# A change to a kernel

A Trainium2 kernel in raw Bass. Each change is traced through the code before it is run; then its result is given, and at the end why.

## The inputs

From the reference program:

~~~python
D_MODEL = 1024
BATCH = 1
SEQ = 256
DEPTH = 1
N_MIXERS = 2
EPS = 1e-6
ATT_Q_HEADS = 16
ATT_KV_HEADS = 4
ATT_GROUP = ATT_Q_HEADS // ATT_KV_HEADS
ATT_HEAD_DIM = 64
WINDOW = 128
ATT_BLOCK = 128
REL_BUCKETS = 32
REL_MAX_DIST = 128
RET_HEADS = 4
RET_QK_DIM = D_MODEL // RET_HEADS
RET_V_DIM = 2 * RET_QK_DIM
RET_CHUNK = 128
ROPE_BASE = 10000.0
FFN_HIDDEN = -(-8 * D_MODEL // (3 * 256)) * 256
DEPTH_2 = 2
GRID_W = 64
CTX_LEN = 256
LN_EPS = 1e-5
HEAD_DIM = 64
N_HEADS_A = D_MODEL // (2 * HEAD_DIM)
V_DIM = 2 * HEAD_DIM
QK_W = N_HEADS_A * 2 * HEAD_DIM
V_W = N_HEADS_A * V_DIM
ATTN_OUT = V_W
ATTN_SCALE = HEAD_DIM ** -0.5
Q_BLOCK = 128
ROPE_AXIS_PAIRS = HEAD_DIM // 4
CHUNK = 128
SGU_GROUPS = 4
SGU_W = D_MODEL // 2
SGU_GC = SGU_W // SGU_GROUPS
AB_IN = 2 * QK_W + V_W + 2 * SGU_W
AB_OUT = ATTN_OUT + SGU_W
AB_SPLITS = [QK_W, 2 * QK_W, 2 * QK_W + V_W, 2 * QK_W + V_W + SGU_W]
POOL_WINDOWS = (2, 4, 8, 16)
N_POOL_GROUPS = len(POOL_WINDOWS)
P_HEADS = 8
def setup_inputs(seed=0):
    out = dict(first_inputs(seed))
    for name, value in second_inputs(seed + 1).items():
        if name != "x":
            out[name + "_2"] = value
    return out
def setup_inputs(seed=0):
    import zlib
    import numpy as np
    out = dict(_drawn_inputs(seed))
    spreads = {}
    factors = {'att_sink': 64.0,
     'mix_norm_pre': 3.535,
     'mix_norm_post': 2.702,
     'ffn_norm_post': 3.246,
     'ada_b_2': 2.995,
     'diff_lam_2': 5.476,
     'diff_norm_g_2': 23.652,
     'sgu_ln_g_2': 22.225,
     'sgu_ln_b_2': 45.488,
     'sgu_b_2': 7.431,
     'pool_scale_2': 4.878}
    for name, (base, spread) in spreads.items():
        noise = np.random.default_rng([zlib.crc32(name.encode()), seed]).standard_normal(out[name].shape)
        drawn = base * np.exp(spread * noise) if base else spread * noise
        out[name] = __import__('jax').numpy.asarray(drawn.astype(out[name].dtype))
    for name, factor in factors.items():
        out[name] = (out[name] * factor).astype(out[name].dtype)
    return out
~~~

## The kernel

This version passes the check below. Parts that the changes do not touch are left out, as marked.

~~~python
from contextlib import ExitStack
import numpy as np
import concourse.bass as bass
from concourse import mybir
F32 = mybir.dt.float32
F32R = mybir.dt.float32r
U32 = mybir.dt.uint32
I32 = mybir.dt.int32
ALU = mybir.AluOpType
ACT = mybir.ActivationFunctionType
X = mybir.AxisListType.X
D = 1024
EPS = 1e-6
LN_EPS = 1e-5
ALPHA = 4.0 ** 0.25
HID = 2816
NEG = -1e30
QKV, WO, FI, FO, IN, AO, END = 0, 6, 10, 32, 43, 59, 65
QKV_ORDER = [0, 1, 4, 5, 2, 3]
WIN_ORDER = [0, 4, 8, 1, 5, 9, 2, 6, 10, 3, 7, 11, 14, 15, 12, 13]
AO_ORDER = [0, 1, 2, 4, 5, 3]
MOD_SLICE = [0, 1, 2, 3, 3, 4, 5, 6, 7, 8]
RING = list(range(2, 11)) + [13, 14, 15]
class Once:
    def __init__(self, e):
        self.e, self.seen = e, {}
    def wait_ge(self, sem, value):
        if self.seen.get(id(sem), 0) < value:
            self.e.wait_ge(sem, value)
            self.seen[id(sem)] = value
def vada(m):
    return m + 1 + min(max(m - 23, 0), 8)
def quarters(n):
    return 8 if IN <= n < AO and 4 <= WIN_ORDER[n - IN] < 12 else 4
def make_plan():
    plan = []
    P = lambda *t: plan.append(t)
    turn = [0]
    def bank(rot):
        turn[0] += 1
        return rot[turn[0] % len(rot)]
    def ada(*ms):
        for m in ms:
            P("lda", m)
            P("ada", m)
    def gemm(n, *banks):
        for q in range(quarters(n)):
            P("gq", n, q, *banks)
    def split(n):
        P("split", n, 0)
        P("split", n, 1)
    def mod(s, b):
        P("modp", s, b)
        P("mod", s, b)
    def xt(i, c, b):
        P("xp", i, c, b)
        P("xt", i, c, b)
        if c:
            P("xl", i, c - 1)
        if c == 7:
            P("xl", i, c)
    def row(w, h, b):
        if h == 0:
            P("rowv", w)
        else:
            P("rowp", w, h - 1, b)
            P("rowa", w, h - 1, b)
# ... lines 68 to 175 left out
            split(n + 2)
    ada(42)
    P("rms", 3)
    P("addn", 1)
    P("ring3")
    P("ldctx")
    P("lam")
    P("gn8")
    for c in range(8):
        xt(2, c, 4 + c % 4)
    split(IN + 1)
    def products():
        group, rope, pend = 0, 0, None
        for i in range(16):
            n, tile = IN + i, WIN_ORDER[i]
            for q in range(quarters(n)):
                b = 6 + group % 2
                P("gq", n, q, b)
                if q in (2, 5) and pend is not None:
                    P("rope2", *pend)
                    pend = None
                if q == 3:
                    P("evac", n, b, rope)
                    if tile < 8:
                        pend = (rope, tile)
                        rope += 1
                    group += 1
                elif q == 7:
                    P("evc", n, b)
                    group += 1
                if q == quarters(n) - 1:
                    P("ldw", n + 2)
                    split(n + 2)
                yield
    steps = iter(range(43, 72))
    mods = {47: 6, 55: 7, 63: 8, 71: 9}
    due = []
    def step(b):
        while due:
            mod(due.pop(), b)
        m = next(steps, None)
        if m is not None:
            ada(m)
            if m in mods:
                due.append(mods[m])
    g = products()
    for k in range(20):
        if k < 8:
            xt(3, k, k % 4)
        if k % 5 == 4:
            step(5)
        next(g)
    for n in range(16):
        for k in range(5):
            if k == 0:
                P("ds", n)
            elif k == 1 and n:
                P("dt", n - 1)
            elif k == 2 and n:
                P("do", n - 1)
                if n % 4 == 0:
                    P("hs", n // 4 - 1)
            elif k == 3:
                P("dn", n)
                if n >= 4 and n % 4 == 1:
                    P("hs2", n // 4 - 1)
            elif k == 4 and n >= 4 and n % 4 in (2, 3):
                h = 2 * (n // 4 - 1) + n % 4 - 2
                P("xp", 4, h, 4)
                P("xt", 4, h, 4)
                P("xl", 4, h)
            if k == 1 or k == 4 and n < 12 and n % 2:
                step(5)
            if n >= 14 and k == 3:
                P("gn", n - 14)
            if n in (6, 7, 8) and k == 2:
                row(2, n - 6, 5)
            if k or n < 12:
                next(g)
    for _ in g:
        pass
    P("gn", 2)
    P("gn", 3)
    def part(i):
        n = AO + i
        for q in range(4):
            P("gq", n, q)
            yield
        if i < 4:
            P("ldw", n + 2)
            split(n + 2)
    g = part(0)
    P("dt", 15)
    next(g)
    P("gate", 0, 1)
    next(g)
    P("do", 15)
    P("hs", 3)
    next(g)
    P("gate", 1, 0)
    next(g)
    next(g, None)
    P("hs2", 3)
    g = part(1)
    next(g)
    P("gate", 2, 1)
    next(g)
    P("gate", 3, 0)
    next(g)
    P("xp", 4, 6, 2)
    P("xt", 4, 6, 2)
    P("xl", 4, 6)
    next(g)
    P("xp", 4, 7, 3)
    P("xt", 4, 7, 3)
    P("xl", 4, 7)
    next(g, None)
    for w in (3, 4, 5):
        P("rowv", w)
        step(2)
        g = part(w - 1)
        next(g)
        row(w, 1, 0)
        next(g)
        row(w, 2, 1)
        for _ in g:
            pass
    step(2)
    P("fold", 0)
    P("sc", 0)
    for _ in part(5):
        pass
    high = (4, 5, 6)
    ready = set()
    def route(ly, t, h):
        P("rt", ly, t, h, 0)
        yield
        yield
        for piece in range(1, 6):
            P("rt", ly, t, h, piece)
            if piece == 5:
                ready.add((ly, t, h))
            yield
# ... lines 319 to 322 left out
        def chunk(i, lo, hi):
            b = bank(high)
            if hi - lo == 256:
                for k in (0, 4):
                    P("pq", ly, s4, i, lo, hi, k, k + 4, b)
                    yield
            else:
                P("pq", ly, s4, i, lo, hi, 0, 8, b)
            P("pqe", ly, s4, i, lo, hi, b)
            yield
# ... lines 333 to 351 left out
    def rowsteps(w, b):
        P("rowv", w)
        yield
        for q in range(2):
            P("rowp", w, q, b)
            yield
            P("rowa", w, q, b)
            yield
    def between(ly):
        for t in range(2):
            P("x", 2 * (2 * ly) + t)
            yield
        if ly == 0:
            P("cols")
            yield
            for w in (6, 7, 8):
                yield from rowsteps(w, 3)
        else:
            yield from rowsteps(9, 3)
        P("ldr", 2 * ly + 1)
    def others(ly):
        for s4 in range(4):
            yield from keys_part(ly, s4)
            yield from route(ly, 0, 2 * s4 + 1)
        yield from between(ly)
        for h in range(8):
            for _ in route(ly, 1, h):
                yield
                yield
    def behind_peer(t):
        P("brn", t)
        yield
        yield
        yield
        for half in range(2):
            P("btp", t, half)
            yield
            P("bte", t, half)
        yield
        P("x", 2 + t)
        yield
    def pool_in(t, s2, b):
        for q in range(2):
            P("pi", t, s2, q, b)
            yield
            yield
        P("pie", t, s2, b)
    def experts(ly, t, g):
        for j in range(128):
            while (ly, t, j // 16) not in ready:
                next(g)
            n = 256 * ly + 128 * t + j
            P("ga", n)
            P("dot", n)
            P("tail", n)
            next(g, None)
    def rest(ly, g):
        yield from g
        if ly == 0:
            P("ldp", 0)
            P("ldp", 1)
            yield from behind_peer(0)
            yield from pool_in(0, 0, 4)
        else:
            P("frn", 0)
            yield
            P("x", 6)
            P("out", 0)
    for ly in range(2):
        P("rn", ly, 0)
        P("tt", ly, 0)
        P("rn", ly, 1)
        P("ldq", ly, 0)
        P("ldq", ly, 1)
        P("ldk", ly)
        g = others(ly)
        while not {(ly, 0, 0), (ly, "h")} <= ready:
# ... lines 429 to 432 left out
        for _ in g:
# ... lines 434 to 482 left out
    def __init__(self):
        self.n = 0
    def up(self):
        self.n += 1
        return self.n
NAME = {"xp": 3, "xt": 3, "mod": 2, "modp": 2, "gq": 3, "evac": 2, "rowp": 3, "rowa": 3, "pi": 4, "pie": 3, "band": 2, "grp": 2,
        "btp": 3, "bte": 3, "pqe": 5, "gate": 2}
class Places:
    def __init__(self, plan):
        self.at, count = {}, {}
        self.bank, self.ev, self.rs, self.rn = {}, {}, {}, {}
# ... lines 494 to 496 left out
        ev = rs = rn = tp = ta = tv = pq = 0
# ... lines 498 to 548 left out
                self.last_pq[a[0], a[1]] = pq
            if kind == "pqe":
                ly, s4, i, lo, hi, b = a
                for t in range(lo // 128, hi // 128):
                    self.pqe_for[ly, t, 2 * s4 + i // 2] = count[kind]
        w = {t: IN + i for i, t in enumerate(WIN_ORDER)}
        self.ev_g, self.ev_u = self.ev[w[15]], self.ev[w[13]]
        self.keys, self.values = [self.evc[w[4 + p]] for p in range(4)], [self.evc[w[8 + p]] for p in range(4)]
    def __call__(self, *name):
        return self.at[name]
    @staticmethod
    def on_dve(kind, t, half):
        return half == 1 and t == (0 if kind == "tt" else 1)
def build(nc, I, out):
    ctx = ExitStack()
    with ctx:
        BASE = 16512
        plan = make_plan()
        nth = Places(plan)
        where = tenants(plan)
        def at(name, kb, shape, dt=F32):
            return nc.alloc_sbuf_tensor_at(name, shape, dt, offset=BASE + int(kb * 1024))
        small_at = [52 * 1024]
        def sb(name, shape, dt=F32):
            n = 4 * int(np.prod(shape[1:]))
            o = small_at[0]
            small_at[0] += (n + 31) // 32 * 32
            assert small_at[0] <= 60 * 1024
            return nc.alloc_sbuf_tensor_at(name, shape, dt, offset=BASE + o)
        def sem(name):
            return ctx.enter_context(nc.semaphore(name))
        XS = at("XS", 0, [128, 2, D])
        H = at("H", 8, [128, 2, D])
        R = [at(f"R{i}", 16 + 4 * i, [128, D]) for i in range(6)]
        CP = at("CP", 40, [128, 912])
        ident, cosT, sinT = CP[:, 0:128], CP[:, 128:384], CP[:, 384:640]
        rotM, iota, flip = CP[:, 640:768], CP[:, 768:784], CP[:, 784:912]
        ACC = at("ACC", 44, [128, 2048])
        junk = at("junk", 60, [128, 1024])[:, :]
        XH, XL = at("XH", 64, [128, 8, 256], F32R), at("XL", 72, [128, 8, 256], F32R)
        WH = [at(f"WH{i}", 104 + 16 * i, [128, 2048], F32R) for i in range(2)]
        WL = [at(f"WL{i}", 112 + 16 * i, [128, 2048], F32R) for i in range(2)]
        XT = at("XT", 204, [128, 3, 256])
        QT, KT, VV = at("QT", 136, [128, 8, 256]), at("KT", 144, [128, 2, 256]), at("VV", 146, [128, 2, 256])
        BE = at("BE", 148, [128, 16, 384])
        Pb = [at(f"P{i}", kb, [128, 2, 256]) for i, kb in enumerate((172, 174, 176, 178, 202))]
        PTb = [at(f"PT{i}", 180 + 2 * i, [128, 4, 128]) for i in range(2)]
        ZB = at("ZB", 184, [128, 5, 16])
        AOH, AOL = at("AOH", 8, [128, 8, 256], F32R), at("AOL", 194, [128, 8, 256], F32R)
        tabk, relb, tabs = at("tabk", 186, [32, 1024]), at("relb", 190, [32, 16]), at("tabs", 191, [16, 512])
        GH, GL = at("GH", 136, [128, 22, 256], F32R), at("GL", 158, [128, 22, 256], F32R)
        SIL = [at(f"SIL{i}", 180 + 2 * i, [128, 512]) for i in range(3)]
        ACX = at("ACX", 190, [128, 2048])
        CH, CL = at("CH", 136, [128, 8, 256], F32R), at("CL", 144, [128, 8, 256], F32R)
        K2, V2, Q2 = at("K2", 152, [128, 8, 512]), at("V2", 168, [128, 4, D]), at("Q2", 184, [128, 8, 256])
        uT, gv = at("uT", 192, [128, 4, 256]), at("gv", 196, [128, 2, 512])
        RO = [at(f"RO{i}", 200 + 2 * i, [128, 512]) for i in range(2)]
        GSH, GSL = at("GSH", 136, [128, 4, 256], F32R), at("GSL", 140, [128, 4, 256], F32R)
        Eb = [at(f"E{i}", 24 + 2 * i, [128, 512]) for i in range(6)]
        aTb = [at(f"AT{i}", 36 + 2 * i, [128, 512]) for i in range(2)]
        OB = [at(f"OB{i}", 60 + 2 * i, [128, 4, 128]) for i in range(2)]
# ... lines 610 to 614 left out
        HT = at("HT", 64, [128, 8, 256])
        PQ, KK = at("PQ", 104, [128, 16, 256]), at("KK", 120, [128, 16, 128])
        SCR = at("SCR", 200, [128, 1280])
# ... lines 618 to 620 left out
        WS = [at(f"W{i}", 80 + 8 * i, [128, 2048]) for i in range(3)] + [
# ... lines 622 to 624 left out
        SM = at("SM", 200, [128, 3, 128])
        ones, one8 = sb("ones", [128, 128]), sb("one8", [128, 8])
        zero8, gn8 = sb("zero8", [128, 8]), sb("gn8", [128, 8])
        C1, C2, C3 = sb("C1", [128, 128]), sb("C2", [128, 128]), sb("C3", [128, 128])
        CS = sb("CS", [128, 24])
        MC = [sb(f"MC{i}", [128, 48]) for i in range(3)]
        MX = sb("MX", [128, 16])
        G1c, G2c, G2c2 = sb("G1c", [128, 16]), sb("G2c", [128, 8]), sb("G2c2", [128, 16])
        GN, tiny = sb("GN", [128, 1]), sb("tiny", [128, 1])
        SZ = sb("SZ", [128, 16])
        bs, mv = sb("bs", [128, 2, 2, 6]), sb("mv", [128, 2, 2])
        st = sb("st", [128, 64])
        SK = sb("SK", [128, 16])
        TV, TI, TF = sb("TV", [128, 2, 16]), sb("TI", [128, 2, 16], U32), sb("TF", [128, 2, 16])
        BV, BI = sb("BV", [128, 16]), sb("BI", [128, 16], U32)
        BA, BAf, IA = sb("BA", [128, 32], U32), sb("BAf", [128, 32]), sb("IA", [128, 48])
        EI = [sb(f"EI{i}", [128, 128], I32) for i in range(2)]
        GT = [sb(f"GT{i}", [128, 128]) for i in range(2)]
        DOT, CF, CG = sb("DOT", [128, 128]), sb("CF", [128, 128]), sb("CG", [128, 128])
        mg = sb("mg", [128, 2])
        lam = st[:, 16:17]
        PS = ctx.enter_context(nc.psum_tensor("PS", [128, 8, 512], F32))
        tab_d = nc.dram_tensor("rel_tab", [16, 512], F32, kind="Internal")
# ... lines 648 to 653 left out
        def small_src(name):
            a = I[name]
            if name in ("ln_g_2", "ln_b_2"):
                a = a[0, 1:2, :]
            if len(a.shape) == 1:
                return a.rearrange("(a b) -> a b", b=128)
            return a.rearrange("r (a b) -> (r a) b", b=128)
        def spread(src):
            return src.partition_broadcast(128).rearrange("p a n -> p (a n)")
        def yb(t):
            return PS[:, 4 + 2 * t:6 + 2 * t, :].rearrange("p a b -> p (a b)")
        def fb(t):
            return PS[:, 2 * t:2 * t + 2, :].rearrange("p a b -> p (a b)")
        def two(b):
            return PS[:, b, :].rearrange("p (c n) -> p c n", c=2)
        def chunk(x, i, t):
            return x[:, i, t * 128:(t + 1) * 128]
        def heads(ap):
            return ap.rearrange("p (a b) -> p a b", a=8)
# ... lines 673 to 698 left out
        def slot(*name):
            k, n, _ = where[name]
            return WS[k], d_gath[k] if name[0] == "ga" else d_slot[k], 16 * (n + 1)
        def vacated(name):
            kind, *a = name
            if kind == "ldw":
                return v_lo, 2 * a[0] + 2
            if kind == "lda":
                return v_ada, vada(a[0])
            if kind == "ldq":
                return p_pq, nth.last_pq[a[0], a[1] // 2]
            if kind == "ga":
                return p_dg, a[0] + 1
            if a[0] < 4:
                return p_pi, nth("pi", 1, a[0] // 2, a[0] % 2)
            if a[0] < 6:
                return (p_band, 8) if a[0] == 4 else (p_grp, 8)
            return p_po, 1
        def last_in(k):
            return [name for name, place in where.items() if place[0] == k][-1]
        y_free = [vacated(last_in(11)), vacated(last_in(12))]
        ROWS = [(MC[0][:, 16:24], R[0], R[1][:, :], 0.0), (MC[0][:, 40:48], R[1], junk, 0.0),
# ... lines 721 to 724 left out
        XTS = [(H, XH, XL, G1c, MC[0]), (H, XH, XL, G2c, MC[0][:, 24:32]), (XS, XH, XL, G1c, MC[1]),
# ... lines 726 to 739 left out
        def in_kind(n):
            t = WIN_ORDER[n - IN]
            return "q" if t < 4 else "k" if t < 8 else "v" if t < 12 else "u" if t < 14 else "g"
        def slab(w, r0, c0):
            return w[r0:r0 + 512, c0:c0 + 512].rearrange("(k p) n -> p k n", p=128)
        def by_k(ap, k):
            return ap[:, :].rearrange("p (k n) -> p k n", k=k)
        def arena(ly):
            return (p_part, 65) if ly == 0 else (p_po, 1)
        def tt_done(name):
            return nth.tt_a[name], nth.tt_v[name]
        block = ctx.enter_context(nc.Block())
        @block.sync
        def _(e):
            w = Once(e)
            for kind, *a in plan:
# ... lines 756 to 792 left out
                            r0 = 256 * (i - 6)
                            e.dma_start(by_k(d, 2), I["pool_w_out_2"][0][r0:r0 + 256, :].rearrange(
                                "(k p) n -> p k n", p=128)).then_inc(d_slot[k], 16)
                elif kind == "ldctx":
                    w.wait_ge(v_add, 4)
                    e.dma_start(H[:, :, :], I["ctx_2"].rearrange("b (t p) d -> p (b t) d", p=128)).then_inc(d_ctx, 16)
                elif kind == "lam":
                    w.wait_ge(v_add, 4)
                    e.dma_start(lamb, I["diff_lam_2"].rearrange("a f d -> a (f d)").partition_broadcast(128)
                                .rearrange("p a n -> p (a n)")).then_inc(d_lam, 16)
                elif kind == "gn" and a[0] == 0:
                    w.wait_ge(p_xt, nth("xp", 3, 7))
                    e.dma_start(lnr[:, 0:512], spread(I["sgu_ln_g_2"][0:1, :])).then_inc(d_gn, 16)
                    e.dma_start(lnr[:, 512:1024], spread(I["sgu_ln_b_2"][0:1, :])).then_inc(d_gn, 16)
                    e.dma_start(H[:, 1, 512:1024], spread(I["sgu_b_2"].rearrange("a g n -> a (g n)"))).then_inc(d_gn, 16)
                    e.dma_start(wsT, I["k_sguT"].rearrange("g q p -> q g p")).then_inc(d_gn, 16)
                elif kind == "fold":
                    ly = a[0]
                    if ly == 0:
                        w.wait_ge(v_add, 4)
                        w.wait_ge(p_do, 16)
                        w.wait_ge(p_row, 12)
                    else:
                        w.wait_ge(v_x, 4)
                    e.dma_start(R[5][:, :], spread(I["ln_g_2"][ly, 0:1, :])).then_inc(d_r5, 16)
                    e.dma_start(R[1][:, :], spread(I["ln_b_2"][ly, 0:1, :])).then_inc(d_r1, 16)
                elif kind == "ldr":
                    ly = a[0] // 2
                    w.wait_ge(v_x, 4 * ly + 2)
                    e.dma_start(R[5][:, :], spread(I["ln_g_2"][ly, 1:2, :])).then_inc(d_r5, 16)
                    w.wait_ge(p_row, 18 if ly == 0 else 20)
                    e.dma_start(R[1][:, :], spread(I["ln_b_2"][ly, 1:2, :])).then_inc(d_r1, 16)
                elif kind == "ldk":
# ... lines 826 to 834 left out
        def _(e):
            w = Once(e)
            for kind, *a in plan:
# ... lines 838 to 865 left out
                elif kind == "gn8":
                    w.wait_ge(v_gn, 1)
                    w.wait_ge(g_init, 4)
                    e.tensor_scalar(gn8[:, :], zero8[:, :], GN[:, 0:1], None, ALU.add).then_inc(g_gn8, 1)
                elif kind == "ga":
                    n = a[0]
                    ly, t, j = n // 256, n // 128 % 2, n % 128
                    k, _, before = where["ga", n]
                    w.wait_ge(v_ei, nth("rt", ly, t, j // 16, 5))
                    if before:
                        w.wait_ge(*vacated(before))
                    w.wait_ge(*arena(ly))
                    e.indirect_dma_start(out=WS[k][:, :], out_offset=None, in_=I[f"k_uv{ly}"][:, :],
                                         in_offset=bass.IndirectOffsetOnAxis(ap=EI[t][:, j:j + 1], axis=0)).then_inc(
                        d_gath[k], 16)
        @block.scalar
        def _(e):
            w = Once(e)
            def act(o, i, f, **kw):
                return e.activation(o, i, f, **kw)
            def sqrt_of(z, n):
                w.wait_ge(v_ms, n)
                act(z, z, ACT.Sqrt).then_inc(a_rt, 1)
            for kind, *a in plan:
# ... lines 890 to 892 left out
                elif kind == "rms":
# ... lines 894 to 904 left out
                    if r == 3:
                        w.wait_ge(p_row, 4)
                    act(junk, XS[:, 0, :] if r % 2 == 0 else yb(0), ACT.Square,
                        accum_out=st[:, 2 * r:2 * r + 1]).then_inc(a_sq, 1)
# ... lines 909 to 913 left out
                elif kind == "split":
# ... lines 915 to 918 left out
                    if n >= 2:
                        w.wait_ge(p_part, n - 1)
                    act(WH[n % 2][:, z], d[:, z], ACT.Copy).then_inc(a_hi, 1)
                elif kind == "xt":
# ... lines 923 to 926 left out
                    if c % 2:
                        w.wait_ge(p_xt, nth("xp", i, c))
                        if i == 4:
                            w.wait_ge(g_gn8, 1)
# ... lines 931 to 934 left out
                        act(z, PS[:, b, 0:256], ACT.Identity, scale=scale[:, c:c + 1],
                            bias=bias[:, c:c + 1]).then_inc(a_xtm, 1)
                        w.wait_ge(a_xtm, nth.turned_by["xt", i, c])
                    else:
                        w.wait_ge(v_xtm, nth.turned_by["xt", i, c])
                    if i == 3:
                        w.wait_ge(v_add, 4)
                    act(dh[:, c, :], z, ACT.Copy).then_inc(a_xth, 1)
                elif kind == "evac":
                    n = a[0]
                    b = a[1] if len(a) > 1 else nth.bank[n]
                    if n < IN:
                        w.wait_ge(p_part, n + 1)
                    elif quarters(n) == 8:
                        w.wait_ge(p_x, nth.dual[n])
                    else:
                        w.wait_ge(p_part, n + 1)
                    if n < WO and QKV_ORDER[n] < 4:
                        for m in range(2):
                            o = QT[:, 2 * QKV_ORDER[n] + m, :].rearrange("p (t n) -> p t n", t=2)[:, :, ::-1]
                            q = act(o, PS[:, b, m * 256:(m + 1) * 256].rearrange("p (t n) -> p t n", t=2), ACT.Copy,
                                    scale=0.125)
                        q.then_inc(a_ev, 1)
                    elif n == 2:
                        act(KT[:, :, :], two(b), ACT.Copy).then_inc(a_ev, 1)
                    elif n == 3:
                        act(VV[:, :, :], two(b), ACT.Copy).then_inc(a_ev, 1)
                    elif n < FO:
                        g, half = (n - FI) // 2, (n - FI) % 2
                        z = SIL[g % 3]
                        if half == 0:
                            if g >= 3:
                                w.wait_ge(v_ffl, g - 2)
                            w.wait_ge(v_ao, 16)
                            act(z[:, :], PS[:, b, :], ACT.Silu).then_inc(a_ev, 1)
                        else:
                            w.wait_ge(v_ff, g + 1)
                            act(GH[:, 2 * g:2 * g + 2, :].rearrange("p a b -> p (a b)"), z[:, :], ACT.Copy).then_inc(
                                a_ff, 1)
                    else:
# ... lines 975 to 977 left out
                        if x in "qk":
                            i = a[2]
                            if i >= 2:
                                w.wait_ge(v_rope, i - 1)
                            act(RO[i % 2][:, :], PS[:, b, :], ACT.Copy).then_inc(a_ev, 1)
                        elif x == "v":
                            z = slice((tile - 8) * 256, (tile - 7) * 256)
                            act(V2[:, 2:4, z], two(b), ACT.Copy).then_inc(a_ev, 1)
                        elif x == "u":
                            h = 2 * (tile - 12)
                            act(uT[:, h:h + 2, :], two(b), ACT.Gelu_apprx_tanh).then_inc(a_ev, 1)
                        else:
                            z = slice((tile - 14) * 256, (tile - 13) * 256)
                            act(gv[:, :, z], two(b), ACT.Gelu_apprx_tanh).then_inc(a_ev, 1)
                elif kind == "evc":
                    n, b = a
                    tile = WIN_ORDER[n - IN]
                    w.wait_ge(p_part, n + 1)
                    if tile < 8:
                        h = 2 * (tile - 4)
                        act(K2[:, h:h + 2, 0:256], two(b), ACT.Copy).then_inc(a_ev, 1)
                    else:
                        z = slice((tile - 8) * 256, (tile - 7) * 256)
                        act(V2[:, 0:2, z], two(b), ACT.Copy).then_inc(a_ev, 1)
                elif kind == "as":
                    n = a[0]
# ... lines 1004 to 1021 left out
                elif kind == "rowv":
# ... lines 1023 to 1026 left out
                    else:
                        w.wait_ge(v_mod, 7 if r < 6 else 10)
                    if r == 1:
                        w.wait_ge(a_sq, 3)
                    elif r == 2:
                        w.wait_ge(v_lam, 1)
                    elif r == 6:
                        w.wait_ge(v_x, nth("x", 1))
                    elif r == 9:
                        w.wait_ge(v_x, nth("x", 5))
                    elif r:
                        w.wait_ge(p_row, 2 * r)
                    act(heads(via), col.unsqueeze(2).to_broadcast([128, 8, 128]), ACT.Identity,
                        bias=ones[:, 0:1] if plus else 0.0).then_inc(a_rv, 1)
                elif kind == "rowa":
                    r, q, b = a
                    w.wait_ge(p_row, 2 * r + q + 1)
                    if r == 1:
                        w.wait_ge(a_row, 2)
# ... lines 1046 to 1063 left out
                        act(RO[0][:, :], gv[:, t, :], ACT.Square, bias=st[:, 8 + t:9 + t],
                            accum_out=st[:, 10 + t:11 + t]).then_inc(a_gsq, 1)
                    sqrt_of(st[:, 10:12], nth.rs["gn", 1])
                elif kind == "gate":
                    g = a[0]
                    w.wait_ge(v_gx, g + 1)
                    w.wait_ge(p_part, AO)
                    act(GSH[:, g, :], XT[:, (nth.use["gate", g] - 1) % 3, :], ACT.Copy).then_inc(a_xth, 1)
                elif kind == "ds":
                    n = a[0]
                    z = st[:, 24 + 8 * (n % 3):32 + 8 * (n % 3)]
                    w.wait_ge(v_dm, n + 1)
                    if n < 3:
# ... lines 1077 to 1087 left out
                elif kind == "do":
                    n = a[0]
                    w.wait_ge(p_do, n + 1)
                    if n >= 8:
                        w.wait_ge(p_xt, nth("xp", 4, 2 * (n // 4) - 3))
                    else:
                        w.wait_ge(a_sq, 4)
# ... lines 1095 to 1105 left out
                elif kind in ("tt", "bte"):
                    ly, t = a if kind == "tt" else (None, a[0])
                    scale, bias = (G2c2[:, 0:8], G2c2[:, 8:16]) if kind == "tt" else (G1c, MC[2])
                    for half in range(2) if kind == "tt" else (a[1],):
# ... lines 1110 to 1112 left out
                        if kind == "tt":
                            w.wait_ge(v_sc, ly + 1)
                            if ly == 0:
                                w.wait_ge(p_part, 65)
                            else:
                                w.wait_ge(p_pi, 8)
# ... lines 1119 to 1161 left out
        def _(e):
            w = Once(e)
            own = Count()
            def rstd(z, n, eps, place):
                e.tensor_scalar(z, z, 1.0 / n, eps, ALU.mult, ALU.add).then_inc(v_ms, 1)
                w.wait_ge(a_rt, place)
                e.reciprocal(z, z).then_inc(v_rs, 1)
                w.wait_ge(v_rs, place)
            def res_norm(name, t, y, row):
                n = nth.rn[name]
                e.tensor_tensor(H[:, t, :], y, row[:, :], ALU.mult).then_inc(v_rb, 1)
                w.wait_ge(v_rb, n)
                if name == ("rn", 0, t):
                    w.wait_ge(p_xt, nth("xp", 2, 7))
                e.scalar_tensor_tensor(out=XS[:, t, :], in0=XS[:, t, :], scalar=ALPHA, in1=H[:, t, :],
                                       op0=ALU.mult, op1=ALU.add).then_inc(v_own, 1)
# ... lines 1178 to 1190 left out
            def affine(dst, src, grow, brow):
                e.tensor_tensor(dst, src, grow[:, :], ALU.mult).then_inc(v_own, 1)
                w.wait_ge(v_own, own.up())
                return e.tensor_tensor(dst, dst, brow[:, :], ALU.add)
            def low(dl, z, dh, u):
                w.wait_ge(a_xth, u + 1)
                e.tensor_tensor(dl, z, dh.bitcast(F32), ALU.subtract).then_inc(v_xtl, 1)
            for kind, *a in plan:
# ... lines 1199 to 1212 left out
                elif kind == "rms":
# ... lines 1214 to 1219 left out
                    else:
                        w.wait_ge(p_part, FI if r == 1 else IN)
                    e.bn_stats(bs[:, 1, 0, :], src[:, 0:512])
                    e.bn_stats(bs[:, 1, 1, :], src[:, 512:1024]).then_inc(v_own, 1)
# ... lines 1224 to 1238 left out
                elif kind == "ada":
# ... lines 1240 to 1244 left out
                    for x in range(2 if both else 1):
                        dst, col = (ACX, 16) if x else (ACC, 0 if m < 24 else 8)
                        sc = CS[:, col + m % 8:col + m % 8 + 1]
                        if m % 8 == 0:
                            if m:
                                w.wait_ge(p_mod, m // 8 + (1 if m > 24 else 0))
                            if m == 24:
                                w.wait_ge(p_part, FI)
                            e.tensor_scalar(dst[:, :], d[:, :], sc, None, ALU.mult).then_inc(v_ada, 1)
                        else:
# ... lines 1255 to 1257 left out
                elif kind == "mod":
                    s, b = a
                    i = MOD_SLICE[s]
                    w.wait_ge(p_mod, s + 1)
                    w.wait_ge(v_small, 1 if i < 3 else 3)
                    dst = MX[:, :] if s == 4 else MC[i // 3][:, i % 3 * 16:i % 3 * 16 + 16]
# ... lines 1264 to 1285 left out
                elif kind == "xt":
# ... lines 1287 to 1289 left out
                    if c % 2 == 0:
                        w.wait_ge(p_xt, nth("xp", i, c))
                        if i == 4:
                            w.wait_ge(g_gn8, 1)
# ... lines 1294 to 1305 left out
                elif kind == "evac":
                    n = a[0]
                    if FI <= n < FO and (n - FI) % 2:
                        g = (n - FI) // 2
                        b = nth.bank[n]
                        z = SIL[g % 3]
                        w.wait_ge(p_part, n + 1)
                        w.wait_ge(a_ev, nth.ev[n - 1])
                        e.tensor_tensor(z[:, :], z[:, :], PS[:, b, :], ALU.mult).then_inc(v_ff, 1)
                        h = GH[:, 2 * g:2 * g + 2, :].rearrange("p a b -> p (a b)")
# ... lines 1316 to 1355 left out
                elif kind == "addn":
                    r = a[0]
                    so = 2 + 4 * r
                    w.wait_ge(a_row, 2 + 2 * r)
                    w.wait_ge(p_xt, nth("xp", r, 7))
                    for t in range(2):
                        e.scalar_tensor_tensor(out=H[:, t, :], in0=yb(t), scalar=st[:, so + t:so + t + 1],
# ... lines 1363 to 1365 left out
                elif kind == "lam":
# ... lines 1367 to 1371 left out
                    w.wait_ge(a_lam, 1)
                    e.tensor_tensor(lam, st[:, 19:20], st[:, 18:19], ALU.subtract).then_inc(v_own, 1)
                    w.wait_ge(v_own, own.up())
                    e.tensor_scalar(lam, lam, -0.2, None, ALU.add).then_inc(v_lam, 1)
                    w.wait_ge(v_small, 2)
                    e.tensor_scalar(GN[:, :], C2[:, c_dn:c_dn + 1], 0.8, None, ALU.mult).then_inc(v_gn, 1)
# ... lines 1378 to 1388 left out
                elif kind == "gn":
                    i = a[0]
                    if i == 0:
                        w.wait_ge(a_ev, nth.ev_g)
                        for t in range(2):
                            q = e.tensor_reduce(st[:, 8 + t:9 + t], gv[:, t, :], X, ALU.add)
# ... lines 1395 to 1410 left out
                elif kind == "gate":
# ... lines 1412 to 1415 left out
                    w.wait_ge(v_xtl, u - 2)
                    for t in range(2):
                        q = e.tensor_tensor(x[:, t * 128:(t + 1) * 128], PS[:, b, t * 128:(t + 1) * 128], bsr[:, g, :],
                                            ALU.add)
                    q.then_inc(v_gb, 1)
                    w.wait_ge(v_gb, g + 1)
                    w.wait_ge(a_ev, nth.ev_u)
                    e.tensor_tensor(x, x, uT[:, g, :], ALU.mult).then_inc(v_gx, 1)
                    low(GSL[:, g, :], x, GSH[:, g, :], u)
                elif kind == "ds":
                    n = a[0]
                    z = st[:, 24 + 8 * (n % 3):32 + 8 * (n % 3)]
                    w.wait_ge(p_ds, n + 1)
# ... lines 1429 to 1480 left out
                elif kind == "sc":
                    ly = a[0]
                    M = MC[1 + ly]
# ... lines 1484 to 1515 left out
                elif kind in ("tt", "bte"):
                    t = a[1] if kind == "tt" else a[0]
                    for half in range(2) if kind == "tt" else (a[1],):
                        if not nth.on_dve(kind, t, half):
                            continue
                        if kind == "tt":
# ... lines 1522 to 1524 left out
                            if a[0] == 0:
                                w.wait_ge(p_part, 65)
                            else:
                                w.wait_ge(p_pi, 8)
# ... lines 1529 to 1554 left out
                elif kind == "cols":
                    M = MC[2]
# ... lines 1557 to 1648 left out
        def _(e):
            w = Once(e)
            free = {b: [] for b in range(8)}
            def take(b):
                for s, n in free[b]:
                    w.wait_ge(s, n)
            def mm3(o, lh, ll, rh, rl, first, last):
                e.matmul(o, lh, rh, start=first, stop=False)
                e.matmul(o, lh, rl, start=False, stop=False)
                return e.matmul(o, ll, rh, start=False, stop=last)
            def turned(i, k):
                w.wait_ge(a_xth, nth.use["xt", i, k])
                w.wait_ge(v_xtl, nth.use["xt", i, k])
            def split_half(n, i):
                w.wait_ge(a_hi, 2 * n + i + 1)
                w.wait_ge(v_lo, 2 * n + i + 1)
            def to_t(n, i, b, q):
                h, l = WH[n % 2], WL[n % 2]
                xh, xl = XTS[i][1:3]
                m = q // 2
                for k in range(4 * (q % 2), 4 * (q % 2) + 4):
                    turned(i, k)
                    split_half(n, k // 4)
                    z = slice(k * 256 + m * 128, k * 256 + m * 128 + 128)
                    p = mm3(PS[:, b, m * 256:(m + 1) * 256], h[:, z], l[:, z], xh[:, k, :], xl[:, k, :], k == 0, k == 7)
                return p
            def to_n(n, i, b, q):
                h, l = WH[n % 2], WL[n % 2]
                xh, xl = XTS[i][1:3]
                t = q // 2
                for k in range(4 * (q % 2), 4 * (q % 2) + 4):
                    turned(i, k)
                    split_half(n, k // 4)
                    z = slice(k * 256, k * 256 + 256)
                    p = mm3(PS[:, b, t * 256:(t + 1) * 256], chunk(xh, k, t), chunk(xl, k, t), h[:, z], l[:, z], k == 0,
                            k == 7)
                return p
            def out_part(n, i, r, nk, x, q):
# ... lines 1687 to 1701 left out
                return p
            def both(xh, xl):
                return lambda i, t: (chunk(xh, i, t), chunk(xl, i, t))
            def xin(i, t):
                if i < 8:
                    turned(4, i)
                    return chunk(XTS[4][1], i, t), chunk(XTS[4][2], i, t)
                w.wait_ge(a_xth, nth.use["gate", i - 8])
                w.wait_ge(v_xtl, nth.use["gate", i - 8])
                return chunk(GSH, i - 8, t), chunk(GSL, i - 8, t)
            for kind, *a in plan:
# ... lines 1713 to 1818 left out
                elif kind == "ao":
                    n = a[0]
                    s2, i, t = units[n]
                    PT = PTb[n % 2]
# ... lines 1823 to 1859 left out
                elif kind == "dt":
                    n = a[0]
                    E = Eb[2 * (n % 3)]
# ... lines 1863 to 2037 left out
def tiled(w):
    n = w.shape[1] // 256
    return np.ascontiguousarray(w.reshape(8, 128, n, 256).transpose(2, 1, 0, 3).reshape(n, 128, 2048))
_INS = ["x", "c", "rel_bias", "att_sink", "ada_w", "ada_b", "mix_norm_pre", "mix_norm_post",
# ... lines 2042 to 2044 left out
def kernel(**inputs):
# ... lines 2046 to 2067 left out
    aps = {n: nc.dram_tensor("in_" + n, a.shape, _mybir.dt.from_np(a.dtype), kind="ExternalInput").ap()
           for n, a in arrays.items()}
    out = nc.dram_tensor("out_0", (1, 256, 1024), _mybir.dt.float32, kind="ExternalOutput").ap()
# ... lines 2071 to 2074 left out
~~~

## The check

Each version is built for the chip and then run in the instruction-level simulator with its race detector on. The run must end, and the outputs must be finite and agree with the reference within bounds. A version can fail by a data race, a semaphore race, a deadlock, NaN or inf, wrong values, a read of memory that it has not written, or a refusal by the build. The simulator fills memory that was never written with NaN and refuses most reads of bytes that still belong to an earlier tile.

## Change 1, to the kernel above

~~~diff
--- before.py
+++ after.py
@@ -17,8 +17,8 @@
 NEG = -1e30
 QKV, WO, FI, FO, IN, AO, END = 0, 6, 10, 32, 43, 59, 65
 QKV_ORDER = [0, 1, 4, 5, 2, 3]
-WIN_ORDER = [0, 4, 8, 1, 5, 9, 2, 6, 10, 3, 7, 11, 14, 15, 12, 13]
-AO_ORDER = [0, 1, 2, 4, 5, 3]
+WIN_ORDER = [0, 4, 8, 1, 5, 9, 14, 2, 6, 10, 15, 3, 7, 11, 12, 13]
+AO_ORDER = [0, 1, 4, 5, 2, 3]
 MOD_SLICE = [0, 1, 2, 3, 3, 4, 5, 6, 7, 8]
 RING = list(range(2, 11)) + [13, 14, 15]
 class Once:
@@ -179,8 +179,7 @@
     P("addn", 1)
     P("ring3")
     P("ldctx")
-    P("lam")
-    P("gn8")
+    P("ldlam")
     for c in range(8):
         xt(2, c, 4 + c % 4)
     split(IN + 1)
@@ -208,7 +207,7 @@
                     split(n + 2)
                 yield
     steps = iter(range(43, 72))
-    mods = {47: 6, 55: 7, 63: 8, 71: 9}
+    mods = {47: 6, 55: 7, 63: 8}
     due = []
     def step(b):
         while due:
@@ -218,93 +217,85 @@
             ada(m)
             if m in mods:
                 due.append(mods[m])
-    g = products()
-    for k in range(20):
-        if k < 8:
-            xt(3, k, k % 4)
-        if k % 5 == 4:
-            step(5)
-        next(g)
-    for n in range(16):
-        for k in range(5):
-            if k == 0:
-                P("ds", n)
-            elif k == 1 and n:
-                P("dt", n - 1)
-            elif k == 2 and n:
-                P("do", n - 1)
-                if n % 4 == 0:
-                    P("hs", n // 4 - 1)
-            elif k == 3:
-                P("dn", n)
-                if n >= 4 and n % 4 == 1:
-                    P("hs2", n // 4 - 1)
-            elif k == 4 and n >= 4 and n % 4 in (2, 3):
-                h = 2 * (n // 4 - 1) + n % 4 - 2
-                P("xp", 4, h, 4)
-                P("xt", 4, h, 4)
-                P("xl", 4, h)
-            if k == 1 or k == 4 and n < 12 and n % 2:
-                step(5)
-            if n >= 14 and k == 3:
-                P("gn", n - 14)
-            if n in (6, 7, 8) and k == 2:
-                row(2, n - 6, 5)
-            if k or n < 12:
-                next(g)
-    for _ in g:
-        pass
-    P("gn", 2)
-    P("gn", 3)
+    def turn_head(h, b):
+        P("xp", 4, h, b)
+        P("xt", 4, h, b)
+        P("xl", 4, h)
     def part(i):
         n = AO + i
         for q in range(4):
             P("gq", n, q)
             yield
-        if i < 4:
-            P("ldw", n + 2)
-            split(n + 2)
-    g = part(0)
+            if q == 3 and i < 4:
+                P("ldw", n + 2)
+                split(n + 2)
+    def fillers():
+        yield from products()
+        for i in range(5):
+            yield from part(i)
+    g = fillers()
+    for k in range(20):
+        if k < 8:
+            xt(3, k, k % 4)
+        if k == 8:
+            P("lam")
+            P("gn8")
+        if k % 5 == 4:
+            step(5)
+        next(g)
+    norms = {9: 0, 10: 1, 11: 2, 12: 3}
+    gates = {(13, 0): 0, (13, 4): 1, (14, 2): 2, (14, 4): 3}
+    for n in range(16):
+        for k in range(6):
+            if k == 0 and n:
+                P("dt", n - 1)
+                if n >= 4 and n % 4 == 1:
+                    P("hs2", n // 4 - 1)
+            elif k == 1:
+                P("ds", n)
+            elif k == 3 and n:
+                P("do", n - 1)
+                if n % 4 == 0:
+                    P("hs", n // 4 - 1)
+            elif k == 4:
+                P("dn", n)
+            elif k == 5:
+                if n >= 4 and n % 4 in (1, 2):
+                    turn_head(2 * (n // 4 - 1) + n % 4 - 1, 4 if n < 13 else 3)
+                if n in norms:
+                    P("gn", norms[n])
+            if k == 2 or k == 5 and n % 2:
+                step(5 if n < 13 else 2)
+            if n in (6, 7, 8) and k == 2:
+                row(2, n - 6, 5)
+            if (n, k) in gates:
+                P("gate", gates[n, k], 2)
+            if k < 5 or n >= 4:
+                next(g)
     P("dt", 15)
     next(g)
-    P("gate", 0, 1)
-    next(g)
+    step(0)
     P("do", 15)
     P("hs", 3)
     next(g)
-    P("gate", 1, 0)
+    P("rowv", 3)
+    row(3, 1, 0)
     next(g)
-    next(g, None)
+    row(3, 2, 1)
     P("hs2", 3)
-    g = part(1)
+    P("rowv", 4)
     next(g)
-    P("gate", 2, 1)
-    next(g)
-    P("gate", 3, 0)
-    next(g)
-    P("xp", 4, 6, 2)
-    P("xt", 4, 6, 2)
-    P("xl", 4, 6)
-    next(g)
-    P("xp", 4, 7, 3)
-    P("xt", 4, 7, 3)
-    P("xl", 4, 7)
-    next(g, None)
-    for w in (3, 4, 5):
-        P("rowv", w)
-        step(2)
-        g = part(w - 1)
-        next(g)
-        row(w, 1, 0)
-        next(g)
-        row(w, 2, 1)
-        for _ in g:
-            pass
-    step(2)
+    turn_head(6, 2)
+    row(4, 1, 0)
+    turn_head(7, 3)
+    row(4, 2, 1)
     P("fold", 0)
     P("sc", 0)
+    for _ in g:
+        pass
     for _ in part(5):
         pass
+    P("modp", 9, 0)
     high = (4, 5, 6)
     ready = set()
     def route(ly, t, h):
@@ -364,7 +355,7 @@
         if ly == 0:
             P("cols")
             yield
-            for w in (6, 7, 8):
+            for w in (5, 6, 7, 8):
                 yield from rowsteps(w, 3)
         else:
             yield from rowsteps(9, 3)
@@ -419,6 +410,8 @@
             P("out", 0)
     for ly in range(2):
         P("rn", ly, 0)
+        if ly == 0:
+            P("mod", 9, 0)
         P("tt", ly, 0)
         P("rn", ly, 1)
         P("ldq", ly, 0)
@@ -552,7 +545,7 @@
                 for t in range(lo // 128, hi // 128):
                     self.pqe_for[ly, t, 2 * s4 + i // 2] = count[kind]
         w = {t: IN + i for i, t in enumerate(WIN_ORDER)}
-        self.ev_g, self.ev_u = self.ev[w[15]], self.ev[w[13]]
+        self.ev_g, self.ev_u = self.ev[w[15]], [self.ev[w[12]], self.ev[w[13]]]
         self.keys, self.values = [self.evc[w[4 + p]] for p in range(4)], [self.evc[w[8 + p]] for p in range(4)]
     def __call__(self, *name):
         return self.at[name]
@@ -796,7 +789,7 @@
                 elif kind == "ldctx":
                     w.wait_ge(v_add, 4)
                     e.dma_start(H[:, :, :], I["ctx_2"].rearrange("b (t p) d -> p (b t) d", p=128)).then_inc(d_ctx, 16)
-                elif kind == "lam":
+                elif kind == "ldlam":
                     w.wait_ge(v_add, 4)
                     e.dma_start(lamb, I["diff_lam_2"].rearrange("a f d -> a (f d)").partition_broadcast(128)
                                 .rearrange("p a n -> p (a n)")).then_inc(d_lam, 16)
@@ -811,7 +804,7 @@
                     if ly == 0:
                         w.wait_ge(v_add, 4)
                         w.wait_ge(p_do, 16)
-                        w.wait_ge(p_row, 12)
+                        w.wait_ge(p_row, 10)
                     else:
                         w.wait_ge(v_x, 4)
                     e.dma_start(R[5][:, :], spread(I["ln_g_2"][ly, 0:1, :])).then_inc(d_r5, 16)
@@ -875,6 +868,7 @@
                     if before:
                         w.wait_ge(*vacated(before))
                     w.wait_ge(*arena(ly))
+                    w.wait_ge(p_mod, 10)
                     e.indirect_dma_start(out=WS[k][:, :], out_offset=None, in_=I[f"k_uv{ly}"][:, :],
                                          in_offset=bass.IndirectOffsetOnAxis(ap=EI[t][:, j:j + 1], axis=0)).then_inc(
                         d_gath[k], 16)
@@ -1030,7 +1024,7 @@
                         w.wait_ge(a_sq, 3)
                     elif r == 2:
                         w.wait_ge(v_lam, 1)
-                    elif r == 6:
+                    elif r == 5:
                         w.wait_ge(v_x, nth("x", 1))
                     elif r == 9:
                         w.wait_ge(v_x, nth("x", 5))
@@ -1067,7 +1061,7 @@
                 elif kind == "gate":
                     g = a[0]
                     w.wait_ge(v_gx, g + 1)
-                    w.wait_ge(p_part, AO)
+                    w.wait_ge(p_part, IN + 14)
                     act(GSH[:, g, :], XT[:, (nth.use["gate", g] - 1) % 3, :], ACT.Copy).then_inc(a_xth, 1)
                 elif kind == "ds":
                     n = a[0]
@@ -1419,7 +1413,7 @@
                                             ALU.add)
                     q.then_inc(v_gb, 1)
                     w.wait_ge(v_gb, g + 1)
-                    w.wait_ge(a_ev, nth.ev_u)
+                    w.wait_ge(a_ev, nth.ev_u[g // 2])
                     e.tensor_tensor(x, x, uT[:, g, :], ALU.mult).then_inc(v_gx, 1)
                     low(GSL[:, g, :], x, GSH[:, g, :], u)
                 elif kind == "ds":
~~~

### Trace

1. The diff by hunk:
 - `WIN_ORDER` moves tiles 14 and 15 (`gv`) forward; `AO_ORDER` puts gate blocks 4, 5 before head blocks 2, 3.
 - `lam` splits into `ldlam` (the DMA) and a later `lam`/`gn8`.
 - `mods` loses 71; `modp 9` comes after `part(5)` on bank 0, `mod 9` after the first `rn`.
 - The head loop has six slots, order dt, ds, do, dn. Gates, head turns, steps and rows 3 and 4 move; banks 2, 3 and 0 serve late steps, gates and turns.
 - Row 5 moves into `between(0)`; `fold` waits `p_row` 10; `r == 5` takes the `v_x` wait.
 - `ev_u` becomes a list; the ACT gate waits `p_part` `IN + 14`; `ga` also waits `p_mod` 10.

2. Generator count. `products` yields 8·4 + 8·8 = 96, and five parts give 20, so 116. Calls: 20 before the heads; n = 0..3 make 5 each (20); n = 4..15 make 6 each (72); that is 112. Four bare `next(g)` follow: 116. No `StopIteration` escapes, and `for _ in g` finishes the tail. Weights: `products` loads up to `AO + 1`, and `part` with i < 4 loads `AO + 2` to `AO + 5`. All six arrive.

3. Step count. k = 4, 9, 14, 19 give 4; `k == 2` gives 16; `k == 5` with odd n gives 8; `step(0)` gives 1. The total is 29, exactly 43..71. m = 63 is the 21st, so slice 8 drains on the 22nd, before `ada(64)`, whose DVE wait is `p_mod` 64//8 + 1 = 9. Nothing remains in `due`.

4. Are q, k, v ready for each head? Yields: tile 0 at 0–3, 4 at 4–11, 8 at 12–19, 1 at 20–23, 5 to 31, 9 to 39, 14 at 40–43, 2 to 47, 6 to 55, 10 to 63, 15 at 64–67, 3 at 68–71, 7 to 79, 11 to 87, 12 at 88–91, 13 at 92–95. Heads start at n = 0: 20, 4: 40, 8: 64, 12: 88. Each group of four begins after its tiles were issued, so no engine waits for a later plan item. `dn n-1` still precedes `dt n-1`.

5. Does the earlier `gn` overwrite `RO[0]` while a rope needs it? `act(RO[0][:, :], gv[:, t, :], ACT.Square, bias=st[:, 8 + t:9 + t]...` uses DVE sums as bias. Tile 3 is rope 6 in `RO[0]`; its `rope2` is emitted at yield 74 (tile 7, q = 2). `gn 0` comes before yield 75, so its sums follow that rope in DVE order; the Trainium skill gives VectorE a strict FIFO queue. Rope 7 uses `RO[1]`. The Square's exact waits are left out, but its bias comes from DVE work behind the rope. `gn 0` itself waits for `ev_g`, tile 15, with tile 14 earlier on ACT.

6. Gates. Gate 0 is at n = 13, k = 0, before yield 94. It needs `uT` from tile 12, whose evac is emitted at 91; `ev_u[0]` names it. Gate 2 at (14, 2) follows yield 95, tile 13. `uT[:, h:h + 2, :]` with h = 0 and 2 matches `g // 2`. `gn 3` is at n = 12. `GSH` and `GSL` lie at 136–144, inside `CH`. Context reads end with tile 11, position 13 in the order, so `p_part` `IN + 14` is exactly the count after it. `low` waits `a_xth`, behind that ACT write, so `GSL` inherits the order.

7. Output parts. Blocks 0, 1 use heads 0–3, turned at n = 5, 6, 9, 10. Part 2 starts at yield 104 and uses gates 0, 1 (n = 13). Part 3 at 108 uses gates 2, 3, emitted before 105. Part 4 at 112 uses heads 4, 5 from n = 13, 14. Part 5 uses heads 6, 7. `xin` waits on each. `out_part` is partly left out, so its use of `AO_ORDER` is not visible.

8. `OB` reuse: `do n` for n ≥ 8 waits `nth("xp", 4, 2 * (n // 4) - 3)`: heads 1 and 3, turned at n = 6 and 10, before `do 8` at n = 9 and `do 12` at n = 13. That closes without a cycle.

9. PSUM banks. Parts accumulate from yield 96, and `yb` covers banks 4–7. n = 13 starts at 94; its k = 2 step comes before yield 96 and already takes bank 2, and the turn at k = 5 takes bank 3. Can these collide with ds, dt or do? PE keeps `free[b]`, and `take(b)` waits for all listed readers; which banks the head products use and how they register is left out. The visible items are paired `modp`/`mod`, `xp`/`xt` and `gate`, so no visible accumulation stays open on banks 2 or 3 across them. This is residual risk, not a found fault.

10. Rows 3 and 4 now precede `turn_head(6)`. Would their scratch hit `OB` at 60–64? Entries beyond row 1 are left out. `lam` loads after `v_add` 4, row 2 waits `v_lam`, and `fold` waits for these rows before loading `R[1]`; all of that suggests `R[1]` as scratch. ACT reaches row 3 after `do 15`, which waited `p_do` 16, so `Eb` and `aTb` have been consumed by PE.

11. Row 5. Its scratch may now hold `ln_b`. `elif r == 5: w.wait_ge(v_x, nth("x", 1))` follows both `x` items in `between(0)`; row 6 then falls to `p_row` 12, after row 5. `fold` waiting 10 equals rows 0–4. `ldr` still waits 18. Rows stay in numeric order, so `2 * r + q + 1` holds. Its consumer is left out; row 9, the last row of the other layer, already sits in `between(1)`, which fits a late use.

12. Late `mod 9`. `modp` reads `ACC` after part 5, so `p_part` 65 no longer covers it; the new `w.wait_ge(p_mod, 10)` in `ga` does. `mod 9` waits only earlier PE work, and rows 6 and up wait `v_mod` 10 afterwards. Does `sc 0` need it? It uses `MC[1]`, slices 3–5, complete at `v_mod` 7; slice 8 goes to `MC[2]`. Its own waits are partly hidden.

13. Deferred `lam`: the DMA keeps `v_add` 4, and `lam`/`gn8` still precede every `xt 4`, which waits `g_gn8`. Nothing visible writes `R[1]` between.

14. Weighing: every visible count agrees and each moved access has a matching wait. The riskiest is the ring gather over `ACC` before `modp 9` reads it, closed by `p_mod` 10; the hidden bank bookkeeping for banks 2 and 3 is the main doubt. The forecast is that it passes.

Verdict before the run: it passes the check (chance of passing: 71 in 100).

### Result

The version passed the check. It also gave the right result on a Trainium2 chip.

## Why change 1 passed

A near version deadlocked:

~~~text
DeadlockException: Deadlock detected!
simulate(): machine quiescent with 33 timeline(s) still parked — deadlock:
  core 0 I-16184: parked on SemWait { wait: SyncWait { sync_type: semaphore, id: 177, ant_name: Some("a_ev"), wait_mode: sem_ge_imm, wait_value: Some(41), wait_reg: None }, receive_overhead_ns: 29 }
  core 0 I-3455: parked on SemWait { wait: SyncWait { sync_type: semaphore, id: 229, ant_name: Some("v_gx"), wait_mode: sem_ge_imm, wait_value: Some(1), wait_reg: None }, receive_overhead_ns: 8 }
[cut]
~~~

From that version to this one:

~~~diff
--- before.py
+++ after.py
@@ -546,5 +546,5 @@
                     self.pqe_for[ly, t, 2 * s4 + i // 2] = count[kind]
         w = {t: IN + i for i, t in enumerate(WIN_ORDER)}
-        self.ev_g, self.ev_u = self.ev[w[15]], self.ev[w[13]]
+        self.ev_g, self.ev_u = self.ev[w[15]], [self.ev[w[12]], self.ev[w[13]]]
         self.keys, self.values = [self.evc[w[4 + p]] for p in range(4)], [self.evc[w[8 + p]] for p in range(4)]
     def __call__(self, *name):
@@ -1414,5 +1414,5 @@
                     q.then_inc(v_gb, 1)
                     w.wait_ge(v_gb, g + 1)
-                    w.wait_ge(a_ev, nth.ev_u)
+                    w.wait_ge(a_ev, nth.ev_u[g // 2])
                     e.tensor_tensor(x, x, uT[:, g, :], ALU.mult).then_inc(v_gx, 1)
                     low(GSL[:, g, :], x, GSH[:, g, :], u)
~~~

The tightest place is gate 0, now emitted at `(13, 0)`, before product yield 94. Tile 12 occupies yields 88–91, so its ACT evacuation is already in the plan. Tile 13 occupies 92–95, and its evacuation is emitted at 95, in slot k = 1, after gate 0.

On ACT, gate 0 begins with `w.wait_ge(v_gx, g + 1)`. That increment comes from the DVE multiply by `uT[:, g, :]`, which first waits on `a_ev`. Gates 0 and 1 read only the `uT` rows that tile 12 fills, so `nth.ev_u[g // 2]` asks for a count ACT reached before parking.

The near version waits for `self.ev[w[13]]`. By the printed increments that count is 6 + 11 + 16 + 8 = 41, against 40 for tile 12. Its message shows waits for `a_ev` 41 and `v_gx` 1: likely DVE and ACT at gate 0. ACT cannot reach tile 13's evacuation, because each engine's stream follows the plan.

The rule comes from the code: a wait must not need an increment that stands later on the waiter's partner than that partner's own wait for what the waiter does only afterwards. The kernel before the change used the same wait safely, because all products were emitted before any gate. Gates 2 and 3, at n = 14, follow tile 13's evacuation and may wait for it.

The trace in hindsight. Step 6 decided it: tile 12's evacuation precedes gate 0 and `ev_u[0]` names it. It did not spell out the cycle, and step 14 ranked another place as riskiest.

Step 9, "already takes bank 2": false. The last due slice drains on the 22nd step, at n = 11, on bank 5; the `step(2)` calls find `due` empty. Gate 0 takes bank 2 at n = 13.

Step 10, "Rows 3 and 4 now precede `turn_head(6)`": false. Row 3 does, but of row 4 only `rowv 4` does; `row(4, 1, 0)` follows `turn_head(6, 2)`.

Steps 5, 7, 9, 10, 11, 12 and 13 rest partly on left-out lines. The passing runs found no bank conflict or scratch fault there.

To carry over. When a consumer moves ahead of some producers in a shared plan, check that each semaphore count it waits for is emitted before the point where the producing engine itself waits on that consumer.
